# A change to a kernel

A Trainium2 kernel in Tile for eight cores. Each change is traced through the code before it is run; then its result is given, and at the end why.

## The inputs

From the reference program:

~~~python
D_MODEL = 1024
BATCH = 1
SEQ = 1024
DEPTH = 2
CHUNK = 64
HG_HEADS = 4
HG_DK = 128
HG_W = HG_HEADS * HG_DK
RET_HEADS = 4
RET_DK = 128
RET_DV = 256
RET_QK = RET_HEADS * RET_DK
RET_V = RET_HEADS * RET_DV
ML_HEADS = 4
ML_DK = 128
ML_DV = 256
ML_QK = ML_HEADS * ML_DK
ML_V = ML_HEADS * ML_DV
CONV_W = 4
D_FF = 4 * D_MODEL
EPS = 1e-6
GATE_CAP = 15.0
ROPE_BASE = 10000.0
N_EVEN = (DEPTH + 1) // 2
N_ODD = DEPTH // 2
EVEN_IN = 4 * HG_W + 2 * RET_QK + 2 * RET_V
EVEN_OUT = HG_W + RET_V
ODD_IN = 2 * ML_QK + 2 * ML_V + 2 * ML_HEADS
kernel_name = 'hybrid_hgrn2_retnet_mlstm'
_drawn_inputs = setup_float32
def setup_float32(seed: int = 0) -> dict:
    key = jax.random.key(0)
    ks = jax.random.split(key, 16)
    f32 = jnp.float32
    def nrm(k, shape, fan_in):
        return jax.random.normal(k, shape, f32) * fan_in ** -0.5
    x = jax.random.normal(ks[0], (BATCH, SEQ, D_MODEL), f32)
    norm_g = 1.0 + 0.05 * jax.random.normal(ks[1], (DEPTH, 4, D_MODEL), f32)
    hg_lower_bound = 0.5 * jax.random.normal(ks[2], (DEPTH + 1, HG_W), f32)
    ev_w_in = nrm(ks[3], (N_EVEN, D_MODEL, EVEN_IN), D_MODEL)
    ev_hg_norm_g = 1.0 + 0.05 * jax.random.normal(ks[4], (N_EVEN, HG_DK), f32)
    ev_ret_norm_g = 1.0 + 0.05 * jax.random.normal(ks[5], (N_EVEN, RET_DV), f32)
    ev_w_out = nrm(ks[6], (N_EVEN, EVEN_OUT, D_MODEL), EVEN_OUT)
    od_w_in = nrm(ks[7], (N_ODD, D_MODEL, ODD_IN), D_MODEL)
    od_conv_w = nrm(ks[8], (N_ODD, CONV_W, 2 * ML_QK), CONV_W)
    od_conv_b = 0.02 * jax.random.normal(ks[9], (N_ODD, 2 * ML_QK), f32)
    kg1, kg2 = jax.random.split(ks[10])
    i_bias = 0.1 * jax.random.normal(kg1, (N_ODD, ML_HEADS), f32)
    f_bias = jnp.linspace(3.0, 6.0, ML_HEADS, dtype=f32)[None, :] + 0.1 * jax.random.normal(kg2, (N_ODD, ML_HEADS), f32)
    od_gate_b = jnp.stack([i_bias, f_bias], axis=1)
    od_ml_norm_g = 1.0 + 0.05 * jax.random.normal(ks[11], (N_ODD, ML_DV), f32)
    od_w_out = nrm(ks[12], (N_ODD, ML_V, D_MODEL), ML_V)
    mlp_w1 = nrm(ks[13], (DEPTH, D_MODEL, D_FF), D_MODEL)
    mlp_w2 = nrm(ks[14], (DEPTH, D_FF, D_MODEL), D_FF)
    return {'x': x, 'norm_g': norm_g, 'hg_lower_bound': hg_lower_bound,
            'ev_w_in': ev_w_in, 'ev_hg_norm_g': ev_hg_norm_g, 'ev_ret_norm_g': ev_ret_norm_g,
            'ev_w_out': ev_w_out, 'od_w_in': od_w_in, 'od_conv_w': od_conv_w, 'od_conv_b': od_conv_b,
            'od_gate_b': od_gate_b, 'od_ml_norm_g': od_ml_norm_g, 'od_w_out': od_w_out,
            'mlp_w1': mlp_w1, 'mlp_w2': mlp_w2}
def setup_float32(seed=0):
    import zlib
    import numpy as np
    out = dict(_drawn_inputs(seed))
    spreads = {}
    factors = {'hg_lower_bound': 3.128, 'od_conv_b': 8.0}
    for name, (base, spread) in spreads.items():
        noise = np.random.default_rng([zlib.crc32(name.encode()), seed]).standard_normal(out[name].shape)
        drawn = base * np.exp(spread * noise) if base else spread * noise
        out[name] = __import__('jax').numpy.asarray(drawn.astype(out[name].dtype))
    for name, factor in factors.items():
        out[name] = (out[name] * factor).astype(out[name].dtype)
    return out
def setup_inputs():
    return {k: jnp.asarray(v).astype(jnp.bfloat16) for k, v in setup_float32(0).items()}
~~~

## The kernel

This version passes the check below. Parts that the changes do not touch are left out, as marked.

~~~python
import numpy as np
import ml_dtypes
from concourse import bass, mybir
F32 = mybir.dt.float32
BF = mybir.dt.bfloat16
U8 = mybir.dt.uint8
ACT = mybir.ActivationFunctionType
ALU = mybir.AluOpType
GROUPS = [list(range(8))]
P = 128
D = 1024
EPS = 1e-6
def input_shard_spec():
    return {"x": (None, ("core_a", "core_b", "hbm"), None)}
def _tables():
    bf = ml_dtypes.bfloat16
    pos = np.arange(1024, dtype=np.float32)
    half = 64
    inv = (10000.0 ** (-np.arange(half, dtype=np.float32) / half)).astype(np.float32)
    ang = pos[:, None] * inv[None, :]
    rope = np.concatenate([np.cos(ang), np.sin(ang)], axis=1).astype(np.float32)
    lg = np.log1p(-np.exp2(-5.0 - np.arange(4, dtype=np.float64)))
    j = np.arange(P, dtype=np.float64)
    dk = 128.0 ** -0.5
    diff = j[None, :] - j[:, None]
    dmask = np.where(diff >= 0, np.exp(lg[:, None, None] * np.maximum(diff, 0)) * dk, 0.0)
    dmask = dmask.transpose(1, 0, 2).reshape(P, 512)
    qd = np.exp(lg[:, None] * (j + 1.0)[None, :])
    qd = np.broadcast_to(qd.reshape(1, 512), (P, 512))
    kd = np.exp(lg[None, :] * (P - 1.0 - j)[:, None]) * dk
    chd = np.exp(lg * P)
    lv = np.zeros((8, P, P), np.uint8)
    s = np.arange(P)[:, None]
    t = np.arange(P)[None, :]
    for l in range(7):
        H = 1 << l
        lv[l] = ((s // (2 * H)) == (t // (2 * H))) & ((s // H) % 2 == 0) & ((t // H) % 2 == 1)
    lv[7] = (s == t)
    causal = (s <= t).astype(np.float32)
    return dict(
        rope=rope,
        dmask=dmask.astype(bf),
        qd=np.ascontiguousarray(qd).astype(bf),
        kd=kd.astype(np.float32),
        chd=chd,
        lv=np.ascontiguousarray(lv.transpose(1, 0, 2).reshape(P, 1024)),
        causal=(causal * (0.25 * 128.0 ** -0.5)).astype(np.float32),
        tri=causal.astype(np.float32),
    )
def kernel(tc, ins, outs):
    nc = tc.nc
    T = _tables()
    V, S, PE, GP = nc.vector, nc.scalar, nc.tensor, nc.gpsimd
    with (
        tc.sbuf_pool(name="const", bufs=1) as cp,
        tc.sbuf_pool(name="wts", bufs=8) as wp,
        tc.sbuf_pool(name="work", bufs=1) as wk,
        tc.psum_pool(name="psA", bufs=4) as psA,
        tc.psum_pool(name="psB", bufs=1) as psB,
    ):
        def ct(shape, dt, name):
            return cp.tile(shape, dt, name=name)
        alias = {
            "EX": "X16", "aT": "X16", "hall": "X16", "every": "X16",
            "sndb": "snd", "rcvb": "rcv", "sndb2": "snd2", "rcvb2": "rcv2",
            "gs1": "gs", "y1": "y0", "yT8": "yT", "yT12": "yT", "om": "yg",
            "Sp": "EXb", "v1": "rv", "hT1": "hT0", "xo": "h",
            "kT": "rqT", "qT": "rqd", "Sm": "Sr", "Wb": "lf", "Wt": "f_", "kw1": "kw",
            "pre_k": "kwT", "pre_q": "qb", "sgk": "sgg", "sgq": "sg", "ropeA": "G",
            "ek": "ropeB", "mxr": "qf", "aT_": "kf",
        }
        def t_(shape, dt, name, tag=None):
            tag = tag or name
            return wk.tile(shape, dt, name=name, tag=alias.get(tag, tag))
        pid = nc.sync.partition_id()
        xb = ct([P, D], BF, "xb")
        nc.sync.dma_start(out=xb[:], in_=ins["x"][0, :, :])
        gn = {}
        def load_bc(name, ap, n, eng):
            t = ct([P, n], BF, name)
            eng.dma_start(out=t[:], in_=ap.unsqueeze(0).to_broadcast([P, n]))
            return t
        for l in range(2):
            for i in range(4):
                gn[l, i] = load_bc(f"gn{l}{i}", ins["norm_g"][l, i, :], D, nc.scalar if (l, i) == (0, 0) else nc.gpsimd)
        hgg = load_bc("hgg", ins["ev_hg_norm_g"][0, :], 128, nc.gpsimd)
        retg = load_bc("retg", ins["ev_ret_norm_g"][0, :], 256, nc.gpsimd)
        mlg = load_bc("mlg", ins["od_ml_norm_g"][0, :], 256, nc.gpsimd)
        gateb = load_bc("gateb", ins["od_gate_b"][0, :, :].flatten(), 8, nc.gpsimd)
        rows = ct([44, 128], BF, "rows")
        nc.scalar.dma_start(out=rows[0:12, :], in_=ins["hg_lower_bound"][:, :].rearrange("l (h d) -> (l h) d", d=128))
        nc.scalar.dma_start(out=rows[12:44, :], in_=ins["od_conv_w"][0, :, :].rearrange("j (c d) -> (j c) d", d=128))
        cbias = ct([1, D], BF, "cbias")
        nc.scalar.dma_start(out=cbias[:], in_=ins["od_conv_b"][:, :])
        wgate = ct([P, 8, 8], BF, "wgate")
        nc.gpsimd.dma_start(out=wgate[:], in_=ins["od_w_in"][0, :, 3072:3080].rearrange("(k p) c -> p k c", p=P))
        def table(name, dt, eng):
            a = T[name]
            dram = nc.inline_tensor(a, name=f"tb_{name}")
            t = ct(list(a.shape), dt, f"c_{name}")
            eng.dma_start(out=t[:], in_=dram[:, :])
            return t
# ... lines 103 to 108 left out
        lv = table("lv", U8, nc.gpsimd)
        causal = table("causal", F32, nc.gpsimd)
        tri = table("tri", F32, nc.gpsimd)
        idb_d = nc.inline_tensor(np.eye(P, dtype=ml_dtypes.bfloat16), name="tb_idb")
        idb = ct([P, P], BF, "idb")
        nc.scalar.dma_start(out=idb[:], in_=idb_d[:, :])
        idf_d = nc.inline_tensor(np.eye(P, dtype=np.float32), name="tb_idf")
        idf = ct([P, P], F32, "idf")
        nc.gpsimd.dma_start(out=idf[:], in_=idf_d[:, :])
        sel_np = np.zeros((8, 3, 8, 3), np.float32)
        for c in range(1, 8):
            for m in range(3):
                sel_np[c, m, c - 1, m] = 1.0
        sel_d = nc.inline_tensor(sel_np.reshape(24, 24).astype(ml_dtypes.bfloat16), name="tb_sel")
        sel = ct([3, 8, 3], BF, "sel")
        nc.sync.dma_start(out=sel[:], in_=sel_d[bass.ds(pid * 3, 3), :].rearrange("k (r m) -> k r m", m=3))
        selh_np = np.zeros((4, 4, P), np.float32)
        for h in range(4):
            selh_np[h, h, :] = 1.0
        selh_d = nc.inline_tensor(selh_np.reshape(4, 512), name="tb_selh")
        selh = ct([4, 4, P], F32, "selh")
        nc.gpsimd.dma_start(out=selh[:], in_=selh_d[:, :].rearrange("k (h p) -> k h p", p=P))
        scan0 = ct([P, 4, P], BF, "scan0")
        nc.gpsimd.memset(scan0[:], 1.0)
        nc.gpsimd.memset(scan0[:, :, 0:1], 0.0)
        onesb = ct([P, P], BF, "onesb")
        nc.gpsimd.memset(onesb[:], 1.0)
        onesf = ct([P, P], F32, "onesf")
        nc.gpsimd.memset(onesf[:], 1.0)
        mhalf = ct([P, 8], F32, "mhalf")
        V.memset(mhalf[:], -0.5)
        V.tensor_scalar(hgg[:], hgg[:], 0.25, None, ALU.mult)
        V.tensor_scalar(retg[:], retg[:], 0.5, None, ALU.mult)
        V.tensor_scalar(mlg[:], mlg[:], 0.5, None, ALU.mult)
        def wcols(w, c0, name):
            t = wp.tile([P, 8, 512], BF, name=name, tag="w")
            src = w[:, c0:c0 + 512].rearrange("(k p) c -> p k c", p=P)
            for q in range(2):
                nc.sync.dma_start(out=t[:, 4 * q:4 * q + 4, :], in_=src[:, 4 * q:4 * q + 4, :])
            return t
        def wrows(w, r0, name):
            t = wp.tile([P, 4, 1024], BF, name=name, tag="w")
            src = w[r0:r0 + 512, :].rearrange("(k p) c -> p k c", p=P)
            for q in range(2):
                nc.sync.dma_start(out=t[:, 2 * q:2 * q + 2, :], in_=src[:, 2 * q:2 * q + 2, :])
            return t
        def bank(name):
            return psA.tile([P, 512], F32, name=name, tag="A")
        def trbank(name):
            return psB.tile([P, 1024], BF, name=name, tag="T")
        def acc2(name):
            return psB.tile([P, 1024], F32, name=name, tag="ACC")
        x = t_([P, D], F32, "x")
        junk = t_([P, D], BF, "junk")
        V.tensor_copy(x[:], xb[:])
        def rsqrt(dst, src):
            n = dst.shape[1]
            GP.tensor_scalar(dst, src, EPS, None, ALU.add)
            GP.tensor_tensor(dst, dst, mhalf[:, :n], ALU.pow)
        def rstd_of(src, n, name):
            ss = t_([P, 1], F32, name + "_ss")
            S.activation(junk[:, :n], src, ACT.Square, scale=float(n) ** -0.5, accum_out=ss[:])
            r = t_([P, 1], F32, name + "_r")
            rsqrt(r[:], ss[:])
            return r
        def transpose_to(dst, src, n):
            for b in range(0, n, 8):
                m = min(8, n - b)
                ps = trbank(f"tr{b}")
                for i in range(m):
                    PE.transpose(ps[:, i * P:(i + 1) * P], src[:, (b + i) * P:(b + i + 1) * P], idb[:])
                V.tensor_copy(dst[:, b:b + m, :], ps[:, :m * P].rearrange("p (i t) -> p i t", t=P))
        def normed(l, i, name):
            r = rstd_of(x[:], D, f"{name}{l}{i}")
            h = t_([P, D], BF, f"h{l}{i}", tag="h")
            V.scalar_tensor_tensor(h[:], x[:], r[:], gn[l, i][:], ALU.mult, ALU.mult)
            return h
        def mm_tok(ps, hT, w, n=512):
            for k in range(8):
                PE.matmul(ps, hT(k), w[:, k, :n], start=(k == 0), stop=(k == 7))
        def mm_ch(ps, i, hT, w):
            for k in range(8):
                PE.matmul(ps, w[:, k, i * P:(i + 1) * P], hT(k), start=(k == 0), stop=(k == 7))
        def tanh_half(src, name, n=512):
            e = t_([P, n], F32, name + "_e", tag="tanh%d" % n)
            S.activation(e[:], src, ACT.Tanh, scale=0.5)
            return e
        def residual(ps, l, i):
            r = rstd_of(ps[:], D, f"res{l}{i}")
            yg = t_([P, D], F32, "yg")
            V.tensor_tensor(yg[:], ps[:], gn[l, i][:], ALU.mult)
            V.scalar_tensor_tensor(x[:], yg[:], r[:], x[:], ALU.mult, ALU.add)
        def alltoall(dst, src, shared):
            with tc.collective(replica_groups=GROUPS, shared_outs=[dst[:]], sems=1) as cc:
                (recv,) = cc.sems
                inc = cc.remote_dma_broadcast_einops(dst[:].bitcast(F32), src[:].bitcast(F32), remote_sem=recv, rearrange="R p S f -> S p R f")
                cc.wait_inc(recv, inc, acquire=[dst[:]])
        def mlp(l):
            h = normed(l, 2, "m")
            hT = t_([P, 8, P], BF, f"hTm{l}", tag="hTm")
            transpose_to(hT, h, 8)
            aT = t_([P, 32, P], BF, f"aT{l}", tag="aT")
            for c in range(8):
                w = wcols(ins["mlp_w1"][l], 512 * c, f"w1_{l}_{c}")
                ps = bank(f"m1_{l}_{c}")
                for i in range(4):
                    mm_ch(ps[:, i * P:(i + 1) * P], i, lambda k: hT[:, k, :], w)
                r_ = t_([P, 512], BF, f"rl{c}", tag=f"rl{c % 2}")
                S.activation(r_[:], ps[:], ACT.Relu)
                V.tensor_tensor(aT[:, 4 * c:4 * c + 4, :], r_[:].rearrange("p (i t) -> p i t", t=P), r_[:].rearrange("p (i t) -> p i t", t=P), ALU.mult)
            y = acc2(f"y{l}")
            for c in range(8):
                w = wrows(ins["mlp_w2"][l], 512 * c, f"w2_{l}_{c}")
                for k in range(4):
                    for n in range(2):
                        PE.matmul(y[:, 512 * n:512 * n + 512], aT[:, 4 * c + k, :], w[:, k, 512 * n:512 * n + 512],
                                  start=(c == 0 and k == 0), stop=(c == 7 and k == 3))
            residual(y, l, 3)
        def out_proj(y, n, w, l):
            yT = t_([P, n, P], BF, f"yT{l}", tag="yT%d" % n)
            transpose_to(yT, y, n)
            o = acc2(f"op{l}")
            for c in range(n // 4):
                wt = wrows(w, 512 * c, f"wo{l}_{c}")
                for k in range(4):
                    for m in range(2):
                        PE.matmul(o[:, 512 * m:512 * m + 512], yT[:, 4 * c + k, :], wt[:, k, 512 * m:512 * m + 512],
                                  start=(c == 0 and k == 0), stop=(c == n // 4 - 1 and k == 3))
            return o
        def hd(ap, h=4):
            return ap.rearrange("p (h d) -> p h d", h=h)
        rps = trbank("rowsT")
# ... lines 241 to 252 left out
        V.reciprocal(lsum[:], lsum[:])
        lb = ct([P, 4], F32, "lb")
        V.tensor_tensor(lb[:], le[:, 0, :], lsum[:], ALU.mult)
        olb = ct([P, 4], F32, "olb")
        V.tensor_scalar(olb[:], lb[:], -1.0, 1.0, ALU.mult, ALU.add)
        h0 = normed(0, 0, "h")
        hT0 = t_([P, 8, P], BF, "hT0")
        transpose_to(hT0, h0, 8)
        h0k = lambda k: hT0[:, k, :]
        evw = ins["ev_w_in"][0]
        snd = t_([P, 8, 200], BF, "snd")
        w = wcols(evw, 512, "w_hf")
        ps = bank("p_hf")
        for i in range(4):
            mm_ch(ps[:, i * P:(i + 1) * P], i, h0k, w)
        sg = t_([P, 512], F32, "sg")
        S.activation(sg[:], ps[:], ACT.Exp, scale=-1.0)
# ... lines 270 to 274 left out
        kf = t_([P, 4, P], BF, "kf")
# ... lines 276 to 282 left out
        kwT = t_([P, 4, P], BF, "kwT")
# ... lines 284 to 293 left out
        ps = bank("p_hi")
# ... lines 295 to 297 left out
        ps = bank("st_hg")
# ... lines 299 to 301 left out
        def rope_of(ps, name):
            cosb = rope[:, 0:64].unsqueeze(1).to_broadcast([P, 8, 64])
            sinb = rope[:, 64:128].unsqueeze(1).to_broadcast([P, 8, 64])
            A = t_([P, 512], F32, name + "_A", tag="ropeA")
            B = t_([P, 512], F32, name + "_B", tag="ropeB")
# ... lines 307 to 316 left out
        ps = bank("p_rk")
# ... lines 318 to 321 left out
        rv = t_([P, 1024], BF, "rv")
        for q in range(2):
            w = wcols(evw, 3072 + 512 * q, f"w_rv{q}")
            ps = bank(f"p_rv{q}")
            mm_tok(ps[:], h0k, w)
            S.copy(rv[:, 512 * q:512 * q + 512], ps[:])
            ps = bank(f"st_ret{q}")
            for hh in range(2):
                h = 2 * q + hh
                PE.matmul(ps[:, hh * 256:hh * 256 + 256], rkd[:, h, :], rv[:, h * 256:h * 256 + 256], start=True, stop=True)
            V.tensor_copy(snd[:, :, 64 + 64 * q:128 + 64 * q].rearrange("p j (h i) -> p h j i", h=2),
                          ps[:].rearrange("p (h j i) -> p h j i", h=2, j=8))
        rcv = t_([P, 8, 200], BF, "rcv")
        alltoall(rcv, snd, None)
        snd2 = t_([P, 8, 192], BF, "snd2")
        st = t_([P, 192], F32, "st")
        GP.memset(snd2[:, 0, :], 0.0)
        V.tensor_copy(st[:], rcv[:, 0, 0:192])
        V.tensor_copy(snd2[:, 1, :], rcv[:, 0, 0:192])
        chd = ct([P, 4], F32, "chdt")
        for h in range(4):
            GP.memset(chd[:, h:h + 1], float(T["chd"][h]))
        for c in range(1, 7):
            dc = rcv[:, c, 192:200].bitcast(F32)
            V.tensor_tensor(st[:, 0:64].rearrange("p (h i) -> p h i", h=4), st[:, 0:64].rearrange("p (h i) -> p h i", h=4),
                            dc.unsqueeze(2).to_broadcast([P, 4, 16]), ALU.mult)
            V.tensor_tensor(st[:, 64:192].rearrange("p (h i) -> p h i", h=4), st[:, 64:192].rearrange("p (h i) -> p h i", h=4),
                            chd[:].unsqueeze(2).to_broadcast([P, 4, 32]), ALU.mult)
            V.tensor_tensor(st[:], st[:], rcv[:, c, 0:192], ALU.add)
            GP.tensor_copy(snd2[:, c + 1, :], st[:])
        rcv2 = t_([P, 8, 192], BF, "rcv2")
        alltoall(rcv2, snd2, None)
        w = wcols(evw, 0, "w_hq")
        ps = bank("p_hq")
        for i in range(4):
            mm_ch(ps[:, i * P:(i + 1) * P], i, h0k, w)
        tq = tanh_half(ps[:], "hq")
        qf = t_([P, 4, P], BF, "qf")
        V.scalar_tensor_tensor(qf[:], hd(tq[:]), 1.0, hd(ps[:]), ALU.add, ALU.mult)
        G = t_([P, 7, 512], BF, "G")
        bb = b[:].rearrange("p h t -> p (h t)")
        EX = t_([P, 7, 512], F32, "EX")
        for l in range(7):
            H = 1 << l
            bv = bb.rearrange("p (n z m) -> p n z m", z=2, m=H)
            ev = EX[:, l, :].rearrange("p (n z m) -> p n z m", z=2, m=H)
            n = 512 // (2 * H)
            ref = bv[:, :, 0, H - 1:H].to_broadcast([P, n, H])
            V.tensor_tensor(ev[:, :, 0, :], ref, bv[:, :, 0, :], ALU.subtract)
            GP.tensor_tensor(ev[:, :, 1, :], bv[:, :, 1, :], ref, ALU.subtract)
        EXb = t_([P, 7, 512], BF, "EXb")
        S.activation(EXb[:].rearrange("p l t -> p (l t)"), EX[:].rearrange("p l t -> p (l t)"), ACT.Exp)
        for l in range(7):
            H = 1 << l
            ev = EXb[:, l, :].rearrange("p (n z m) -> p n z m", z=2, m=H)
            gv = G[:, l, :].rearrange("p (n z m) -> p n z m", z=2, m=H)
            kv = kf[:].rearrange("p h t -> p (h t)").rearrange("p (n z m) -> p n z m", z=2, m=H)
            qv = qf[:].rearrange("p h t -> p (h t)").rearrange("p (n z m) -> p n z m", z=2, m=H)
            V.tensor_tensor(gv[:, :, 0, :], ev[:, :, 0, :], kv[:, :, 0, :], ALU.mult)
            V.tensor_tensor(gv[:, :, 1, :], ev[:, :, 1, :], qv[:, :, 1, :], ALU.mult)
        eb = t_([P, 4, P], BF, "eb")
        S.activation(eb[:], b[:], ACT.Exp)
        qb = t_([P, 4, P], BF, "qb")
        V.tensor_tensor(qb[:], eb[:], qf[:], ALU.mult)
        Sh = t_([P, 4, P], BF, "Sh")
        V.memset(Sh[:], 0.0)
        for l in range(8):
            ps = bank(f"sc{l}")
            for h in range(4):
                if l < 7:
# ... lines 392 to 397 left out
        ps = bank("p_rq")
# ... lines 399 to 408 left out
        ps = bank("sc_ret")
# ... lines 410 to 414 left out
        for q, c0 in enumerate((1536, 4096, 4608)):
            w = wcols(evw, c0, f"w_g{q}")
            ps = bank(f"p_g{q}")
            mm_tok(ps[:], h0k, w)
            tg = tanh_half(ps[:], f"g{q}")
            gg = hgg[:].unsqueeze(1).to_broadcast([P, 4, 128]) if q == 0 else retg[:].unsqueeze(1).to_broadcast([P, 2, 256])
            nh = 4 if q == 0 else 2
            V.scalar_tensor_tensor(tg[:], tg[:], 1.0, ps[:], ALU.add, ALU.mult)
            GP.tensor_tensor(hd(gs[:, 512 * q:512 * q + 512], nh), hd(tg[:], nh), gg, ALU.mult)
        Oh = psB.tile([P, 512], F32, name="Oh", tag="O")
        Or = acc2("Or")
        for h in range(4):
            sl = slice(h * P, (h + 1) * P)
            PE.matmul(Oh[:, sl], Sh[:, h, :], vh[:, sl], start=True, stop=False)
            PE.matmul(Oh[:, sl], qb[:, h, :], rcv2[:, :, h * 16:h * 16 + 16], start=False, stop=True)
        for h in range(4):
            sl = slice(h * 256, (h + 1) * 256)
            PE.matmul(Or[:, sl], Sr[:, h * P:(h + 1) * P], rv[:, sl], start=True, stop=False)
            PE.matmul(Or[:, sl], rqd[:, h * P:(h + 1) * P], rcv2[:, :, 64 + h * 32:96 + h * 32], start=False, stop=True)
        ss = t_([P, 8], F32, "ss8")
# ... lines 435 to 440 left out
        for h in range(4):
# ... lines 442 to 444 left out
            V.scalar_tensor_tensor(y0[:, sl2], Or[:, h * 256:(h + 1) * 256], rs[:, 4 + h:5 + h], gs[:, sl2], ALU.mult, ALU.mult)
        o = out_proj(y0, 12, ins["ev_w_out"][0], 0)
        residual(o, 0, 1)
        mlp(0)
        diag = ct([P, 32, P], BF, "diag")
        for i in range(32):
            GP.tensor_scalar(diag[:, i, :], idb[:], chv[:, 12 + i:13 + i], None, ALU.mult)
        h1 = normed(1, 0, "h")
        hall = t_([3, 8, D], BF, "hall")
        with tc.collective(replica_groups=GROUPS, shared_outs=[hall[:]], sems=1) as cc:
            (recv,) = cc.sems
            inc = cc.remote_dma_broadcast_einops(hall[:], h1[125:128, :], remote_sem=recv, repeat="R p f -> S p R f")
            cc.wait_inc(recv, inc, acquire=[hall[:]])
        hT1 = t_([P, 8, 131], BF, "hT1")
        tps = trbank("tr_h1")
        for i in range(8):
            PE.transpose(tps[:, i * P:(i + 1) * P], h1[:, i * P:(i + 1) * P], idb[:])
        V.tensor_copy(hT1[:, :, 3:131], tps[:].rearrange("p (i t) -> p i t", t=P))
        h1k = lambda k: hT1[:, k, 3:131]
        odw = ins["od_w_in"][0]
        ps = bank("p_if")
        for k in range(8):
# ... lines 467 to 475 left out
        ps = bank("p_F")
        PE.matmul(ps[:, 0:4], tri[:], lf1[:], start=True, stop=True)
        PE.matmul(ps[:, 4:8], onesf[:], lf1[:], start=True, stop=True)
        FF = t_([P, 8], F32, "FF")
# ... lines 480 to 482 left out
        ps = bank("p_aT")
# ... lines 484 to 490 left out
        ps = bank("p_mxb")
# ... lines 492 to 498 left out
        ps = bank("p_mxc")
# ... lines 500 to 509 left out
        v1 = t_([P, D], BF, "v1")
        for q in range(2):
            w = wcols(odw, 1024 + 512 * q, f"w_v{q}")
            ps = bank(f"p_v{q}")
            mm_tok(ps[:], h1k, w)
            S.copy(v1[:, 512 * q:512 * q + 512], ps[:])
        ps = bank("p_halo")
        for k in range(8):
            for r in range(8):
                PE.matmul(ps[:, 3 * k:3 * k + 3], hall[:, r, k * P:(k + 1) * P], sel[:, r, :], start=(r == 0), stop=(r == 7))
        V.tensor_copy(hT1[:, :, 0:3], ps[:, 0:24].rearrange("p (k m) -> p k m", m=3))
        qkT = {}
        for nm, c0 in (("k", 512), ("q", 0)):
            w = wcols(odw, c0, f"w_{nm}")
            pre = t_([P, 4, 131], BF, f"pre_{nm}")
            for half in range(2):
                ps = bank(f"pp_{nm}{half}")
                pv = ps[:].rearrange("p (i t) -> p i t", t=256)
                for i in range(2):
# ... lines 529 to 548 left out
        sndb = t_([P, 8, W1], BF, "sndb")
# ... lines 550 to 556 left out
        ps = bank("st_n")
        for h in range(4):
            PE.matmul(ps[:, h:h + 1], kw1[:, h, :], onesb[:, 0:1], start=True, stop=True)
        V.tensor_copy(sndb[:, :, 128:132], ps[:, 0:4].unsqueeze(1).to_broadcast([P, 8, 4]))
        FA = t_([P, 8], F32, "FA")
        V.tensor_copy(FA[:, 0:4], FF[:, 4:8])
        V.tensor_tensor(FA[:, 4:8], FF[:, 4:8], Am[:], ALU.add)
        GP.tensor_copy(sndb[:, :, 132:148].bitcast(F32), FA[:].unsqueeze(1).to_broadcast([P, 8, 8]))
        rcvb = t_([P, 8, W1], BF, "rcvb")
        alltoall(rcvb, sndb, None)
        sndb2 = t_([P, 8, W1], BF, "sndb2")
        mi = t_([P, 4, 9], F32, "mi")
        GP.memset(mi[:], 0.0)
        fa = t_([P, 2, 4, 8], F32, "fa")
        V.tensor_copy(fa[:].rearrange("p z h r -> p r z h"), rcvb[:, :, 132:148].bitcast(F32).rearrange("p r (z h) -> p r z h", z=2))
        for h in range(4):
            V.tensor_tensor_scan(mi[:, h, 1:9], fa[:, 0, h, :], fa[:, 1, h, :], 0.0, ALU.add, ALU.max)
# ... lines 574 to 578 left out
        Sp = t_([P, 8, 132], F32, "Sp")
# ... lines 580 to 583 left out
        for c in range(0, 7):
            if c > 0:
                pr = t_([P, 132], F32, f"pr{c}", tag="pr")
                V.tensor_tensor(pr[:, 0:128].rearrange("p (h i) -> p h i", h=4), Sp[:, c - 1, 0:128].rearrange("p (h i) -> p h i", h=4),
                                co[:, 0, :, c].unsqueeze(2).to_broadcast([P, 4, 32]), ALU.mult)
                V.tensor_tensor(pr[:, 128:132], Sp[:, c - 1, 128:132], co[:, 0, :, c], ALU.mult)
                V.tensor_tensor(Sp[:, c, :], Sp[:, c, :], pr[:], ALU.add)
            GP.tensor_copy(sndb2[:, c + 1, 0:132], Sp[:, c, :])
        GP.memset(sndb2[:, :, 132:148], 0.0)
        GP.tensor_copy(sndb2[:, :, 132:140].bitcast(F32), mi[:, :, 0:8].rearrange("p h r -> p r h"))
        rcvb2 = t_([P, 8, W1], BF, "rcvb2")
        alltoall(rcvb2, sndb2, None)
        ps = bank("sc_ml")
        for h in range(4):
            PE.matmul(ps[:, h * P:(h + 1) * P], kT[:, h * P:(h + 1) * P], qT[:, h * P:(h + 1) * P], start=True, stop=True)
        Sm = t_([P, 4, P], BF, "Sm")
        V.tensor_tensor(Sm[:], hd(ps[:]), Wb[:], ALU.mult)
        Oi = acc2("Oi")
        dps = psB.tile([P, 512], F32, name="dps", tag="O")
        for h in range(4):
            PE.matmul(Oi[:, h * 256:h * 256 + 256], Sm[:, h, :], v1[:, h * 256:h * 256 + 256], start=True, stop=True)
            PE.matmul(dps[:, h:h + 1], Sm[:, h, :], onesb[:, 0:1], start=True, stop=True)
        gs1 = t_([P, D], BF, "gs1")
        for q in range(2):
            w = wcols(odw, 2048 + 512 * q, f"w_og{q}")
            ps = bank(f"p_og{q}")
            mm_tok(ps[:], h1k, w)
            tg = tanh_half(ps[:], f"og{q}")
# ... lines 612 to 642 left out
        for h in range(4):
            sl = slice(h * 256, h * 256 + 256)
            V.scalar_tensor_tensor(y1[:, sl], om[:, sl], rs4[:, h:h + 1], gs1[:, sl], ALU.mult, ALU.mult)
        o = out_proj(y1, 8, ins["od_w_out"][0], 1)
        residual(o, 1, 1)
        mlp(1)
        xo = t_([P, D], BF, "xo")
        V.tensor_copy(xo[:], x[:])
        every = t_([P, 8, D], BF, "every")
        with tc.collective(replica_groups=GROUPS, shared_outs=[every[:]], sems=1) as cc:
            (recv,) = cc.sems
            inc = cc.remote_dma_broadcast_einops(every[:], xo[:], remote_sem=recv, repeat="R p f -> S p R f")
            cc.wait_inc(recv, inc, acquire=[every[:]])
        nc.sync.dma_start(out=outs[0][0, :, :].rearrange("(r p) c -> p r c", p=P), in_=every[:])
~~~

## The check

Each version is built for the chip and then run in the instruction-level simulator with its race detector on. The run must end, and the outputs must be finite and agree with the reference within bounds. A version can fail by a data race, a semaphore race, a deadlock, NaN or inf, wrong values, a read of memory that it has not written, or a refusal by the build. The simulator fills memory that was never written with NaN and refuses most reads of bytes that still belong to an earlier tile. Tile gives a tile its slot at its first write; tiles of one tag take their slots in the order in which the code first writes them, while other ready work may be reordered; a deadlock over slots is found when the kernel is built.

## Change 1, to the kernel above

~~~diff
--- before.py
+++ after.py
@@ -1,6 +1,8 @@
 import numpy as np
 import ml_dtypes
+import functools
 from concourse import bass, mybir
+from concourse.libnrt import PhysicalAddress, get_dma_mask_from_physical, logical_to_physical_core_id
 F32 = mybir.dt.float32
 BF = mybir.dt.bfloat16
 U8 = mybir.dt.uint8
@@ -11,7 +13,25 @@
 D = 1024
 EPS = 1e-6
 def input_shard_spec():
-    return {"x": (None, ("core_a", "core_b", "hbm"), None)}
+    return {
+        "x": (None, ("core_a", "core_b", "hbm"), None),
+        "mlp_w1": (None, None, "hbm"),
+        "mlp_w2": (None, "hbm", None),
+    }
+@functools.cache
+def _phys(node):
+    return [logical_to_physical_core_id(lg, node, trn_type="TRN2") for lg in range(128)]
+def _route(arm, target):
+    lg = (arm.logical - arm.logical % 8 + target) % 128
+    ps = arm.pa.phys
+    pd = _phys(arm.node_id_4 & 1)[lg]
+    assert pd // 8 == ps // 8
+    pa = PhysicalAddress.from_phys(pd)
+    return pa.pnc, pa.rid, get_dma_mask_from_physical(ps, pd)
+def _arrival(arm, source):
+    base = arm.logical - arm.logical % 8
+    ps = _phys(arm.node_id_4 & 1)[base + source]
+    return bin(get_dma_mask_from_physical(ps, arm.pa.phys)).count("1")
 def _tables():
     bf = ml_dtypes.bfloat16
     pos = np.arange(1024, dtype=np.float32)
@@ -53,26 +73,26 @@
     V, S, PE, GP = nc.vector, nc.scalar, nc.tensor, nc.gpsimd
     with (
         tc.sbuf_pool(name="const", bufs=1) as cp,
-        tc.sbuf_pool(name="wts", bufs=8) as wp,
+        tc.sbuf_pool(name="wts", bufs=6) as wp,
         tc.sbuf_pool(name="work", bufs=1) as wk,
-        tc.psum_pool(name="psA", bufs=4) as psA,
+        tc.psum_pool(name="psA", bufs=3) as psA,
         tc.psum_pool(name="psB", bufs=1) as psB,
     ):
         def ct(shape, dt, name):
             return cp.tile(shape, dt, name=name)
         alias = {
-            "EX": "X16", "aT": "X16", "hall": "X16", "every": "X16",
-            "sndb": "snd", "rcvb": "rcv", "sndb2": "snd2", "rcvb2": "rcv2",
+                        "sndb": "snd", "sndb2": "snd2",
             "gs1": "gs", "y1": "y0", "yT8": "yT", "yT12": "yT", "om": "yg",
-            "Sp": "EXb", "v1": "rv", "hT1": "hT0", "xo": "h",
+            "Sp": "G", "v1": "rv", "hT1": "hT0", "xo": "h",
             "kT": "rqT", "qT": "rqd", "Sm": "Sr", "Wb": "lf", "Wt": "f_", "kw1": "kw",
-            "pre_k": "kwT", "pre_q": "qb", "sgk": "sgg", "sgq": "sg", "ropeA": "G",
+            "pre_k": "kwT", "pre_q": "qb", "sgk": "sgg", "sgq": "sg", "ropeA": "yg",
             "ek": "ropeB", "mxr": "qf", "aT_": "kf",
         }
         def t_(shape, dt, name, tag=None):
             tag = tag or name
             return wk.tile(shape, dt, name=name, tag=alias.get(tag, tag))
         pid = nc.sync.partition_id()
+        pid_ = nc.partition_id()
         xb = ct([P, D], BF, "xb")
         nc.sync.dma_start(out=xb[:], in_=ins["x"][0, :, :])
         gn = {}
@@ -80,9 +100,14 @@
             t = ct([P, n], BF, name)
             eng.dma_start(out=t[:], in_=ap.unsqueeze(0).to_broadcast([P, n]))
             return t
-        for l in range(2):
-            for i in range(4):
-                gn[l, i] = load_bc(f"gn{l}{i}", ins["norm_g"][l, i, :], D, nc.scalar if (l, i) == (0, 0) else nc.gpsimd)
+        grow = ct([8, D], BF, "grow")
+        nc.scalar.dma_start(out=grow[:], in_=ins["norm_g"][:, :, :].rearrange("l i d -> (l i) d"))
+        selg_np = np.zeros((8, 8, P), ml_dtypes.bfloat16)
+        for i in range(8):
+            selg_np[i, i, :] = 1.0
+        selg_d = nc.inline_tensor(selg_np.reshape(8, 1024), name="tb_selg")
+        selg = ct([8, 8, P], BF, "selg")
+        nc.scalar.dma_start(out=selg[:], in_=selg_d[:, :].rearrange("k (h p) -> k h p", p=P))
         hgg = load_bc("hgg", ins["ev_hg_norm_g"][0, :], 128, nc.gpsimd)
         retg = load_bc("retg", ins["ev_ret_norm_g"][0, :], 256, nc.gpsimd)
         mlg = load_bc("mlg", ins["od_ml_norm_g"][0, :], 256, nc.gpsimd)
@@ -115,13 +140,11 @@
         idf_d = nc.inline_tensor(np.eye(P, dtype=np.float32), name="tb_idf")
         idf = ct([P, P], F32, "idf")
         nc.gpsimd.dma_start(out=idf[:], in_=idf_d[:, :])
-        sel_np = np.zeros((8, 3, 8, 3), np.float32)
-        for c in range(1, 8):
-            for m in range(3):
-                sel_np[c, m, c - 1, m] = 1.0
-        sel_d = nc.inline_tensor(sel_np.reshape(24, 24).astype(ml_dtypes.bfloat16), name="tb_sel")
-        sel = ct([3, 8, 3], BF, "sel")
-        nc.sync.dma_start(out=sel[:], in_=sel_d[bass.ds(pid * 3, 3), :].rearrange("k (r m) -> k r m", m=3))
+        sel_np = np.zeros((8, 3, 3), np.float32)
+        sel_np[1:] = np.eye(3)
+        sel_d = nc.inline_tensor(sel_np.reshape(24, 3).astype(ml_dtypes.bfloat16), name="tb_sel")
+        sel = ct([3, 3], BF, "sel")
+        nc.sync.dma_start(out=sel[:], in_=sel_d[bass.ds(pid * 3, 3), :])
         selh_np = np.zeros((4, 4, P), np.float32)
         for h in range(4):
             selh_np[h, h, :] = 1.0
@@ -140,24 +163,39 @@
         V.tensor_scalar(hgg[:], hgg[:], 0.25, None, ALU.mult)
         V.tensor_scalar(retg[:], retg[:], 0.5, None, ALU.mult)
         V.tensor_scalar(mlg[:], mlg[:], 0.5, None, ALU.mult)
+        sent = []
+        def wdma(dst, src):
+            d = nc.sync.dma_start(out=dst, in_=src)
+            if len(sent) >= 4:
+                tc.add_manual_dep(d.ins, sent[-4].ins.name,
+                                  mybir.DependencyInfo(mybir.DependencyClass.Sync, mybir.DependencyReason.DATA), reason="throttle")
+            sent.append(d)
         def wcols(w, c0, name):
             t = wp.tile([P, 8, 512], BF, name=name, tag="w")
             src = w[:, c0:c0 + 512].rearrange("(k p) c -> p k c", p=P)
-            for q in range(2):
-                nc.sync.dma_start(out=t[:, 4 * q:4 * q + 4, :], in_=src[:, 4 * q:4 * q + 4, :])
+            for q in range(4):
+                wdma(t[:, 2 * q:2 * q + 2, :], src[:, 2 * q:2 * q + 2, :])
             return t
         def wrows(w, r0, name):
             t = wp.tile([P, 4, 1024], BF, name=name, tag="w")
             src = w[r0:r0 + 512, :].rearrange("(k p) c -> p k c", p=P)
-            for q in range(2):
-                nc.sync.dma_start(out=t[:, 2 * q:2 * q + 2, :], in_=src[:, 2 * q:2 * q + 2, :])
+            for q in range(4):
+                wdma(t[:, q:q + 1, :], src[:, q:q + 1, :])
             return t
         def bank(name):
             return psA.tile([P, 512], F32, name=name, tag="A")
         def trbank(name):
             return psB.tile([P, 1024], BF, name=name, tag="T")
         def acc2(name):
-            return psB.tile([P, 1024], F32, name=name, tag="ACC")
+            return psB.tile([P, 1024], F32, name=name, tag="ACC", bufs=2)
+        def gain(l, i):
+            g = ct([P, D], BF, f"gn{l}{i}")
+            ps = psB.tile([P, 1024], F32, name=f"gps{l}{i}", tag="ACC", bufs=2)
+            for n in range(2):
+                PE.matmul(ps[:, 512 * n:512 * n + 512], selg[:, 4 * l + i, :], grow[:, 512 * n:512 * n + 512], start=True, stop=True)
+            S.copy(g[:], ps[:])
+            gn[l, i] = g
+        gain(0, 0)
         x = t_([P, D], F32, "x")
         junk = t_([P, D], BF, "junk")
         V.tensor_copy(x[:], xb[:])
@@ -198,31 +236,51 @@
             yg = t_([P, D], F32, "yg")
             V.tensor_tensor(yg[:], ps[:], gn[l, i][:], ALU.mult)
             V.scalar_tensor_tensor(x[:], yg[:], r[:], x[:], ALU.mult, ALU.add)
-        def alltoall(dst, src, shared):
-            with tc.collective(replica_groups=GROUPS, shared_outs=[dst[:]], sems=1) as cc:
+        def alltoall(dst, src, stream):
+            with tc.collective(replica_groups=GROUPS, shared_outs=[dst[:]], sems=1, stream=stream) as cc:
                 (recv,) = cc.sems
                 inc = cc.remote_dma_broadcast_einops(dst[:].bitcast(F32), src[:].bitcast(F32), remote_sem=recv, rearrange="R p S f -> S p R f")
                 cc.wait_inc(recv, inc, acquire=[dst[:]])
+        def to_partner(dst, src, stream):
+            with tc.collective(replica_groups=GROUPS, shared_outs=[dst], sems=1, stream=stream) as cc:
+                for arm in tc.SwitchCoreId([mybir.EngineType.Pool]):
+                    pnc, rid, mask = _route(arm, (arm.logical % 8) ^ 1)
+                    assert mask == 0xFFFF
+                    cc.remote_dma(dst, src, remote_sem=cc.sems[0], pid=pnc, routing_id=rid, dma_engine_mask=mask)
+                cc.wait_inc(cc.sems[0], 16, acquire=[dst])
         def mlp(l):
             h = normed(l, 2, "m")
             hT = t_([P, 8, P], BF, f"hTm{l}", tag="hTm")
+            hTp = t_([P, 8, P], BF, f"hTp{l}", tag="hTp")
             transpose_to(hT, h, 8)
-            aT = t_([P, 32, P], BF, f"aT{l}", tag="aT")
-            for c in range(8):
-                w = wcols(ins["mlp_w1"][l], 512 * c, f"w1_{l}_{c}")
-                ps = bank(f"m1_{l}_{c}")
+            to_partner(hTp[:], hT[:], f"mh{l}")
+            aT = t_([P, 2, 16, P], BF, f"aT{l}", tag="aT")
+            ws = [wcols(ins["mlp_w1"][l], 512 * c, f"w1_{l}_{c}") for c in range(4)]
+            for c, z in ((0, 0), (1, 0), (0, 1), (1, 1), (2, 0), (2, 1), (3, 0), (3, 1)):
+                src = hTp if z else hT
+                ps = bank(f"m1_{l}_{c}_{z}")
                 for i in range(4):
-                    mm_ch(ps[:, i * P:(i + 1) * P], i, lambda k: hT[:, k, :], w)
-                r_ = t_([P, 512], BF, f"rl{c}", tag=f"rl{c % 2}")
+                    mm_ch(ps[:, i * P:(i + 1) * P], i, lambda k: src[:, k, :], ws[c])
+                r_ = t_([P, 512], BF, f"rl{l}{c}{z}", tag=f"rl{z}")
                 S.activation(r_[:], ps[:], ACT.Relu)
-                V.tensor_tensor(aT[:, 4 * c:4 * c + 4, :], r_[:].rearrange("p (i t) -> p i t", t=P), r_[:].rearrange("p (i t) -> p i t", t=P), ALU.mult)
-            y = acc2(f"y{l}")
-            for c in range(8):
-                w = wrows(ins["mlp_w2"][l], 512 * c, f"w2_{l}_{c}")
-                for k in range(4):
-                    for n in range(2):
-                        PE.matmul(y[:, 512 * n:512 * n + 512], aT[:, 4 * c + k, :], w[:, k, 512 * n:512 * n + 512],
-                                  start=(c == 0 and k == 0), stop=(c == 7 and k == 3))
+                V.tensor_tensor(aT[:, z, 4 * c:4 * c + 4, :], r_[:].rearrange("p (i t) -> p i t", t=P), r_[:].rearrange("p (i t) -> p i t", t=P), ALU.mult)
+            w2 = [wrows(ins["mlp_w2"][l], 512 * c, f"w2_{l}_{c}") for c in range(4)]
+            yp = t_([P, D], BF, f"yp{l}", tag="yp")
+            yq = t_([P, D], BF, f"yq{l}", tag="yq")
+            y1_ = acc2(f"yB{l}")
+            for n in range(2):
+                for c in range(16):
+                    PE.matmul(y1_[:, 512 * n:512 * n + 512], aT[:, 1, c, :], w2[c // 4][:, c % 4, 512 * n:512 * n + 512],
+                              start=(c == 0), stop=(c == 15))
+                S.copy(yp[:, 512 * n:512 * n + 512], y1_[:, 512 * n:512 * n + 512])
+            to_partner(yq[:], yp[:], f"my{l}")
+            y = acc2(f"yA{l}")
+            for n in range(2):
+                for c in range(16):
+                    PE.matmul(y[:, 512 * n:512 * n + 512], aT[:, 0, c, :], w2[c // 4][:, c % 4, 512 * n:512 * n + 512],
+                              start=(c == 0), stop=False)
+            for n in range(2):
+                PE.matmul(y[:, 512 * n:512 * n + 512], idb[:], yq[:, 512 * n:512 * n + 512], start=False, stop=True)
             residual(y, l, 3)
         def out_proj(y, n, w, l):
             yT = t_([P, n, P], BF, f"yT{l}", tag="yT%d" % n)
@@ -256,6 +314,8 @@
         olb = ct([P, 4], F32, "olb")
         V.tensor_scalar(olb[:], lb[:], -1.0, 1.0, ALU.mult, ALU.add)
         h0 = normed(0, 0, "h")
+        for l, i in ((0, 1), (0, 2), (0, 3), (1, 0), (1, 1), (1, 2), (1, 3)):
+            gain(l, i)
         hT0 = t_([P, 8, P], BF, "hT0")
         transpose_to(hT0, h0, 8)
         h0k = lambda k: hT0[:, k, :]
@@ -332,7 +392,7 @@
             V.tensor_copy(snd[:, :, 64 + 64 * q:128 + 64 * q].rearrange("p j (h i) -> p h j i", h=2),
                           ps[:].rearrange("p (h j i) -> p h j i", h=2, j=8))
         rcv = t_([P, 8, 200], BF, "rcv")
-        alltoall(rcv, snd, None)
+        alltoall(rcv, snd, "a0")
         snd2 = t_([P, 8, 192], BF, "snd2")
         st = t_([P, 192], F32, "st")
         GP.memset(snd2[:, 0, :], 0.0)
@@ -350,7 +410,7 @@
             V.tensor_tensor(st[:], st[:], rcv[:, c, 0:192], ALU.add)
             GP.tensor_copy(snd2[:, c + 1, :], st[:])
         rcv2 = t_([P, 8, 192], BF, "rcv2")
-        alltoall(rcv2, snd2, None)
+        alltoall(rcv2, snd2, "a1")
         w = wcols(evw, 0, "w_hq")
         ps = bank("p_hq")
         for i in range(4):
@@ -360,25 +420,21 @@
         V.scalar_tensor_tensor(qf[:], hd(tq[:]), 1.0, hd(ps[:]), ALU.add, ALU.mult)
         G = t_([P, 7, 512], BF, "G")
         bb = b[:].rearrange("p h t -> p (h t)")
-        EX = t_([P, 7, 512], F32, "EX")
+        kfl = kf[:].rearrange("p h t -> p (h t)")
+        qfl = qf[:].rearrange("p h t -> p (h t)")
         for l in range(7):
             H = 1 << l
-            bv = bb.rearrange("p (n z m) -> p n z m", z=2, m=H)
-            ev = EX[:, l, :].rearrange("p (n z m) -> p n z m", z=2, m=H)
+            lvl = lambda ap: ap.rearrange("p (n z m) -> p n z m", z=2, m=H)
+            EX = t_([P, 512], F32, f"EX{l}", tag=f"EX{l % 2}")
+            EXb = t_([P, 512], BF, f"EXb{l}", tag=f"EXb{l % 2}")
+            bv, ev, eb_, gv = lvl(bb), lvl(EX[:]), lvl(EXb[:]), lvl(G[:, l, :])
             n = 512 // (2 * H)
             ref = bv[:, :, 0, H - 1:H].to_broadcast([P, n, H])
             V.tensor_tensor(ev[:, :, 0, :], ref, bv[:, :, 0, :], ALU.subtract)
             GP.tensor_tensor(ev[:, :, 1, :], bv[:, :, 1, :], ref, ALU.subtract)
-        EXb = t_([P, 7, 512], BF, "EXb")
-        S.activation(EXb[:].rearrange("p l t -> p (l t)"), EX[:].rearrange("p l t -> p (l t)"), ACT.Exp)
-        for l in range(7):
-            H = 1 << l
-            ev = EXb[:, l, :].rearrange("p (n z m) -> p n z m", z=2, m=H)
-            gv = G[:, l, :].rearrange("p (n z m) -> p n z m", z=2, m=H)
-            kv = kf[:].rearrange("p h t -> p (h t)").rearrange("p (n z m) -> p n z m", z=2, m=H)
-            qv = qf[:].rearrange("p h t -> p (h t)").rearrange("p (n z m) -> p n z m", z=2, m=H)
-            V.tensor_tensor(gv[:, :, 0, :], ev[:, :, 0, :], kv[:, :, 0, :], ALU.mult)
-            V.tensor_tensor(gv[:, :, 1, :], ev[:, :, 1, :], qv[:, :, 1, :], ALU.mult)
+            S.activation(EXb[:], EX[:], ACT.Exp)
+            V.tensor_tensor(gv[:, :, 0, :], eb_[:, :, 0, :], lvl(kfl)[:, :, 0, :], ALU.mult)
+            V.tensor_tensor(gv[:, :, 1, :], eb_[:, :, 1, :], lvl(qfl)[:, :, 1, :], ALU.mult)
         eb = t_([P, 4, P], BF, "eb")
         S.activation(eb[:], b[:], ACT.Exp)
         qb = t_([P, 4, P], BF, "qb")
@@ -421,7 +477,7 @@
             nh = 4 if q == 0 else 2
             V.scalar_tensor_tensor(tg[:], tg[:], 1.0, ps[:], ALU.add, ALU.mult)
             GP.tensor_tensor(hd(gs[:, 512 * q:512 * q + 512], nh), hd(tg[:], nh), gg, ALU.mult)
-        Oh = psB.tile([P, 512], F32, name="Oh", tag="O")
+        Oh = acc2("Oh")
         Or = acc2("Or")
         for h in range(4):
             sl = slice(h * P, (h + 1) * P)
@@ -450,11 +506,13 @@
         for i in range(32):
             GP.tensor_scalar(diag[:, i, :], idb[:], chv[:, 12 + i:13 + i], None, ALU.mult)
         h1 = normed(1, 0, "h")
-        hall = t_([3, 8, D], BF, "hall")
-        with tc.collective(replica_groups=GROUPS, shared_outs=[hall[:]], sems=1) as cc:
-            (recv,) = cc.sems
-            inc = cc.remote_dma_broadcast_einops(hall[:], h1[125:128, :], remote_sem=recv, repeat="R p f -> S p R f")
-            cc.wait_inc(recv, inc, acquire=[hall[:]])
+        hall = t_([3, D], BF, "hall")
+        with tc.collective(replica_groups=GROUPS, shared_outs=[hall[:]], sems=1, stream="a4") as cc:
+            for arm in tc.SwitchCoreId([mybir.EngineType.Pool]):
+                r = arm.logical % 8
+                pnc, rid, mask = _route(arm, r + 1 if r < 7 else 0)
+                cc.remote_dma(hall[:], h1[125:128, :], remote_sem=cc.sems[0], pid=pnc, routing_id=rid, dma_engine_mask=mask)
+                cc.wait_inc(cc.sems[0], _arrival(arm, (r - 1) % 8), acquire=[hall[:]])
         hT1 = t_([P, 8, 131], BF, "hT1")
         tps = trbank("tr_h1")
         for i in range(8):
@@ -515,8 +573,7 @@
             S.copy(v1[:, 512 * q:512 * q + 512], ps[:])
         ps = bank("p_halo")
         for k in range(8):
-            for r in range(8):
-                PE.matmul(ps[:, 3 * k:3 * k + 3], hall[:, r, k * P:(k + 1) * P], sel[:, r, :], start=(r == 0), stop=(r == 7))
+            PE.matmul(ps[:, 3 * k:3 * k + 3], hall[:, k * P:(k + 1) * P], sel[:], start=True, stop=True)
         V.tensor_copy(hT1[:, :, 0:3], ps[:, 0:24].rearrange("p (k m) -> p k m", m=3))
         qkT = {}
         for nm, c0 in (("k", 512), ("q", 0)):
@@ -563,7 +620,7 @@
         V.tensor_tensor(FA[:, 4:8], FF[:, 4:8], Am[:], ALU.add)
         GP.tensor_copy(sndb[:, :, 132:148].bitcast(F32), FA[:].unsqueeze(1).to_broadcast([P, 8, 8]))
         rcvb = t_([P, 8, W1], BF, "rcvb")
-        alltoall(rcvb, sndb, None)
+        alltoall(rcvb, sndb, "a2")
         sndb2 = t_([P, 8, W1], BF, "sndb2")
         mi = t_([P, 4, 9], F32, "mi")
         GP.memset(mi[:], 0.0)
@@ -592,14 +649,14 @@
         GP.memset(sndb2[:, :, 132:148], 0.0)
         GP.tensor_copy(sndb2[:, :, 132:140].bitcast(F32), mi[:, :, 0:8].rearrange("p h r -> p r h"))
         rcvb2 = t_([P, 8, W1], BF, "rcvb2")
-        alltoall(rcvb2, sndb2, None)
+        alltoall(rcvb2, sndb2, "a3")
         ps = bank("sc_ml")
         for h in range(4):
             PE.matmul(ps[:, h * P:(h + 1) * P], kT[:, h * P:(h + 1) * P], qT[:, h * P:(h + 1) * P], start=True, stop=True)
         Sm = t_([P, 4, P], BF, "Sm")
         V.tensor_tensor(Sm[:], hd(ps[:]), Wb[:], ALU.mult)
         Oi = acc2("Oi")
-        dps = psB.tile([P, 512], F32, name="dps", tag="O")
+        dps = acc2("dps")
         for h in range(4):
             PE.matmul(Oi[:, h * 256:h * 256 + 256], Sm[:, h, :], v1[:, h * 256:h * 256 + 256], start=True, stop=True)
             PE.matmul(dps[:, h:h + 1], Sm[:, h, :], onesb[:, 0:1], start=True, stop=True)
@@ -648,9 +705,18 @@
         mlp(1)
         xo = t_([P, D], BF, "xo")
         V.tensor_copy(xo[:], x[:])
-        every = t_([P, 8, D], BF, "every")
-        with tc.collective(replica_groups=GROUPS, shared_outs=[every[:]], sems=1) as cc:
-            (recv,) = cc.sems
-            inc = cc.remote_dma_broadcast_einops(every[:], xo[:], remote_sem=recv, repeat="R p f -> S p R f")
-            cc.wait_inc(recv, inc, acquire=[every[:]])
-        nc.sync.dma_start(out=outs[0][0, :, :].rearrange("(r p) c -> p r c", p=P), in_=every[:])
+        ev = [wp.tile([P, 4, D], BF, name=f"every{z}", tag="w") for z in range(2)]
+        with tc.collective(replica_groups=GROUPS, shared_outs=[ev[0][:], ev[1][:]], sems=1, stream="a5") as cc:
+            for arm in tc.SwitchCoreId([mybir.EngineType.Pool]):
+                r = arm.logical % 8
+                if r == 0:
+                    cc.wait_entry_barrier(synchronizes=[])
+                    cc.wait_inc(cc.sems[0], sum(_arrival(arm, z) for z in range(1, 8)), acquire=[ev[0][:], ev[1][:]])
+                else:
+                    pnc, rid, mask = _route(arm, 0)
+                    cc.remote_dma(ev[r // 4][:, r % 4, :], xo[:], remote_sem=cc.sems[0], pid=pnc, routing_id=rid, dma_engine_mask=mask)
+        oap = outs[0][0, :, :].rearrange("(r p) c -> p r c", p=P)
+        nc.sync.dma_start(out=oap[:, 0, :], in_=xo[:])
+        with tc.If(pid_ == 0):
+            nc.sync.dma_start(out=oap[:, 1:4, :], in_=ev[0][:, 1:4, :])
+            nc.scalar.dma_start(out=oap[:, 4:8, :], in_=ev[1][:])
~~~

### Trace

1. Hunks in diff order.
 - Imports, `_phys`, `_route`, `_arrival`: core addresses, DMA masks, increment counts.
 - Shard spec: `mlp_w1` columns and `mlp_w2` rows split over `"hbm"`.
 - Pools: `wts` 8 to 6 slots, `psA` 4 to 3 banks.
 - Aliases: `X16` gone; `rcvb`, `rcvb2`, `aT`, `hall` get own tags; `Sp` on `G`; `ropeA` on `yg`.
 - `grow`, `selg`, `gain`: norm gains broadcast by matmul through `ACC`.
 - `sel` becomes [3, 3]; weight DMAs go in quarters with a manual dependency; `ACC` gets `bufs=2`.
 - `alltoall` takes a stream; `to_partner` is new; `mlp` is split over a pair.
 - EX levels become separate [P, 512] tiles; `Oh` and `dps` move to `ACC`.
 - Halo goes to the neighbour only; the final gather goes to core 0 only.

2. PSUM space. `psA` holds 3 banks. `trbank` is 1024 bf16 = 2048 B, one bank. `ACC` is 1024 fp32 = 4096 B, two banks, times 2 slots = 4. With tag `O` gone the sum is 3 + 1 + 4 = 8, exactly the eight banks the Trainium skill's PSUM page gives.

3. SBUF space. `wts` falls by 16 KiB and the 16 KiB `X16` disappears, as does the 7 KiB `EXb`. Added per partition: `aT` 8 KiB, `hall` 2, EX0/EX1 4, EXb0/EXb1 2, `hTp`, `yp`, `yq` 6, `grow` and `selg` 4, `rcvb` and `rcvb2` about 4.6. That is about 30.6 against 39 removed, so use shrinks.

4. `gain`. `grow` row 4l+i holds `norm_g[l, i]` through `"l i d -> (l i) d"`. `selg[i, i, :] = 1` makes lhsT [8, 128] with a single row of ones, so each matmul puts that row on all 128 partitions. Trips (0,0), (0,3), (1,3) pick rows 0, 3, 7. Each half is one bank, `start=True, stop=True`. One nonzero product per sum keeps the bf16 value exact. `gain(0, 0)` precedes `normed(0, 0, "h")`; the other seven precede `residual`. Every `gn` key is written before use.

5. `ACC` slots: can two slots lock? Eight gains each end at `S.copy`. Then `Oh` and `Or` take both slots. `o` needs one of them, and the visible reads of `Or` into `y0` precede `out_proj`; the `Oh` reads are in left-out lines before it. After `o`, `yB0` takes the other slot, and `yA0` needs the slot of `o`, which `residual(o, 0, 1)` has read before `mlp(0)` normalises `x`. `Oi` and `dps` repeat the pattern. No first write waits on a later reader in the printed lines.

6. Accumulation groups. The skill's PSUM page warns that a `first_mm` clears bits over a whole bank and quadrants. In `yA`, columns 0–511 are one bank and 512–1023 another. For n=0, c=0 starts, c=1..15 add; n=1 starts in the other bank; then `idb @ yq` adds to each with `start=False`. No second start falls in a bank with an open group. `Oh` closes each head's group (`stop=True`) before the next start. The p_halo matmuls are single and closed.

7. `mlp` arithmetic. x is sharded with `"hbm"` last, so that bit is the low bit of the rank if the axis has two positions; 4 chunks of 512 = 2048 = half of 4096 agree. Partner r^1 then holds the other half and adjacent tokens. z=1 multiplies the partner's `hTp` with the local half; `yp` goes back and arrives as `yq`. Thus `y` = own tokens × own half + own tokens × other half. `aT[:, z, 4c:4c+4]` covers 16 chunks for each z; `w2[c // 4][:, c % 4]` matches for c=0, 7, 15. The lambda over `src` is called at once. `yq` is rounded to bf16 once, like other activations here.

8. `wts` with six slots. `ws` takes four and `w2[0]`, `w2[1]` two more. `w2[2]` needs `ws[0]`, last read at trip (0, 1), which depends on `hTp`, not on `w2`. `w2[3]` needs `ws[1]`, freed at (1, 1). Next comes the throttle: `add_manual_dep(d.ins, sent[-4].ins.name, ...)`. Which end waits? The builder's edges for queuing behind an instruction run from the later to the earlier, so `d` waits on the fourth DMA before it. All are on sync in code order, so this edge points backward and closes no cycle.

9. Partner exchange. Each core sends on Pool, then waits for 16; `assert mask == 0xFFFF` ties 16 to sixteen engines. `shared_outs=[dst]` with a separate stream lists `hTp` and `yq`, so a second-layer write has the collective's entry ready signal to wait on, as `rcv` has. Both partners send before they wait, so no mutual wait arises. `yp` is written by `S.copy` for both halves before `yp[:]` is sent.

10. Halo. r sends rows 125–127 to r+1, 7 to 0, so every core has one sender; the wait uses `_arrival(arm, (r - 1) % 8)`: core 0 counts from 7, core 3 from 2, core 7 from 6. Count and send mask come from the same function of source and destination. Core 0's received rows are finite and its `sel` rows are zero (`sel_np[1:] = np.eye(3)`). lhsT [3, 128] and rhs [3, 3] give [128, 3], the former shape.

11. EX rewrite. `EX{l % 2}` and `EXb{l % 2}` alternate; `EX{l % 2}` is written fully: z=0 by VectorE, z=1 by GpSimd, both over n·H = 256 columns for H=1, 8, 64. `S.activation` reads it after both. `lvl` uses the current H. `G` is filled in full. `Sp` (8·132·4 = 4224 B) fits G's 7168 and comes long after its score reads. `ropeA` (2048 B) fits `yg`; its uses inside `rope_of` are partly left out, but both rope calls precede the first `yg`.

12. Final gather. `ev` tiles are 8 KiB on tag `w`, listed in `shared_outs`, so peers write after core 0's slots are ready. Rank 1 writes `ev[0][:, 1]`, 4 writes `ev[1][:, 0]`, 7 writes `ev[1][:, 3]`. Core 0 waits for the sum over seven sources, which only all arrivals together can meet. `ev[0][:, 0]` is never written, and the store reads only `1:4`; row block 0 comes from `xo`. The If holds sync and scalar DMAs of disjoint blocks.

13. Cores 1–7 now store their own `xo` in block 0 and nothing else. Is that wrong output? The former kernel had each core write the whole output, which would collide if the buffer were common, so buffers are per core; whether any but core 0's is compared cannot be read from the code. The deliberate `pid_ == 0` guard suits core 0's being the result. This stays the main risk, as wrong values or unwritten output.

14. Weighing: no certain fault is left. The riskiest new access is the peers' writing into `ev`, slots that held weights; likely `shared_outs=[ev[0][:], ev[1][:]]` with `wait_entry_barrier` and the summed `wait_inc` closes it. The forecast is a pass, with the core-0-only output and the address helpers as remaining doubt.

Verdict before the run: it passes the check (chance of passing: 72 in 100).

### Result

The version passed the check.

## Why change 1 passed

A near version read memory that it had not written, or went out of bounds:

~~~text
concourse.bass_interp.WorkerFailure: Worker process crashed during simulation: 3 (exit code 1), 4 (exit code 1), 7 (exit code 1), 8 (exit code 1)
Worker 3 raised RuntimeError: Attempt to read data for sbuf tensor every0_5258 (id: 241) accessed memory that's potentially conflicting with
- w1_1_2_4341 (line 173, id: 221)
(The other workers' errors are in this exception's `raised`, and on stderr.)
~~~

From that version to this one:

~~~diff
--- before.py
+++ after.py
@@ -93,4 +93,5 @@
             return wk.tile(shape, dt, name=name, tag=alias.get(tag, tag))
         pid = nc.sync.partition_id()
+        pid_ = nc.partition_id()
         xb = ct([P, D], BF, "xb")
         nc.sync.dma_start(out=xb[:], in_=ins["x"][0, :, :])
@@ -717,4 +718,5 @@
         oap = outs[0][0, :, :].rearrange("(r p) c -> p r c", p=P)
         nc.sync.dma_start(out=oap[:, 0, :], in_=xo[:])
-        nc.sync.dma_start(out=oap[:, 1:4, :], in_=ev[0][:, 1:4, :])
-        nc.scalar.dma_start(out=oap[:, 4:8, :], in_=ev[1][:])
+        with tc.If(pid_ == 0):
+            nc.sync.dma_start(out=oap[:, 1:4, :], in_=ev[0][:, 1:4, :])
+            nc.scalar.dma_start(out=oap[:, 4:8, :], in_=ev[1][:])
~~~

The near version broke at the final gather. Only the arm `if r == 0` announces a count. The other seven push `xo` into core 0's `ev[r // 4][:, r % 4, :]`, so on cores 1 to 7 nothing writes `ev`. `cc.wait_inc` merely declares a count, and after the join it is padded for the other arms, so a later read there is not held back by missing data.

The tag `w` has six slots. From `mlp(1)` on it receives four `w1` tiles, four `w2` tiles, then `every0` and `every1`. `every0` is ninth, six after the third, so it takes the slot of `w1_1_2`.

The near version stored `ev[0][:, 1:4, :]` on every core. Workers 3, 4, 7 and 8 crashed; worker 3's message says a read of `every0` meets bytes of `w1_1_2`. The rule is the checker's, as the section on the check states it and the message shows: most reads of bytes that still belong to an earlier tile are refused, this one among them.

`with tc.If(pid_ == 0):` confines both stores to the core whose `ev` was filled. There they wait for the sum of `_arrival` over sources 1 to 7. `ev[0][:, 0]` stays unwritten, and `1:4` skips it; `oap[:, 0, :]` comes from `xo`.

On a chip. No chip run of this version is shown, and a pass in the simulator leaves that open.

The trace in hindsight. The forecast was right, but step 14 gives the guard too little. It says `shared_outs` "with `wait_entry_barrier` and the summed `wait_inc` closes it"; the peers' writes, which reach core 0 only, are held back by the ready signal of the collective that lists `ev` in `shared_outs`, not by core 0's `wait_entry_barrier`, and none of these covers the stores' reads on cores 1 to 7, which only the `If` keeps from happening. Step 13 found that guard but linked it to which output is compared, not to stale slot bytes.

Step 9, "Each core sends on Pool, then waits for 16", is false: the wait executes nothing, and later accesses to `dst` wait. Its "Both partners send before they wait" falls with it as a reason, because Pool does not wait there at all. Step 12, "Core 0 waits", has the same fault: its `ev` stores wait.

The pass settles that core 0's gathered result suffices here, and that the throttle edge of step 8, inferred, closes no cycle. Step 11 rested partly on left-out lines.

To carry over. When a gather to all cores becomes a gather to one, check every later read of the destination on the cores that receive nothing: a declared count does not fill their slot; a guard on the core id, as here, keeps the read from happening.
